# A change to a kernel

A Trainium2 kernel in Tile. Each change is traced through the code before it is run; then its result is given, and at the end why.

## The inputs

From the reference program:

~~~python
D_MODEL = 2048
BATCH = 1
SEQ = 256
DEPTH = 1
N_BRANCH = 4
BRANCH_W = D_MODEL // 4
FOX_HEADS = 8
FOX_HD = BRANCH_W // FOX_HEADS
Q_BLOCK = 128
CONV_W = BRANCH_W
CONV_K = 31
GLA_HEADS = 4
GLA_DK = BRANCH_W // 2
GLA_DV = BRANCH_W
GLA_HK = GLA_DK // GLA_HEADS
GLA_HV = GLA_DV // GLA_HEADS
GLA_RANK = 16
GLA_TEMP = 16.0
GLA_CHUNK = 16
POOL_GROUPS = 4
POOL_GW = BRANCH_W // POOL_GROUPS
POOL_WINDOWS = (2, 4, 8, 16)
D_FF = 5632
FFN_K = 3
EPS = 1e-6
IN_SIZES = (BRANCH_W, BRANCH_W, BRANCH_W, FOX_HEADS,
            2 * CONV_W,
            GLA_DK, GLA_DK, GLA_DV, GLA_RANK, GLA_DV,
            BRANCH_W,
            N_BRANCH * D_MODEL)
D_IN = sum(IN_SIZES)
kernel_name = "hybrid_fox_conformer_gla_pool_block"
_first_inputs = setup_inputs
_narrow_inputs = setup_inputs
~~~

The reference program's inputs, by name, type and shape:

~~~text
x: float32 [1, 256, 2048]
norm1_g: float32 [1, 2048]
w_in: float32 [1, 2048, 12824]
fox_fb: float32 [1, 8]
fox_qg: float32 [1, 64]
fox_kg: float32 [1, 64]
conv_dw: float32 [1, 31, 512]
conv_db: float32 [1, 512]
conv_ln_g: float32 [1, 512]
conv_ln_b: float32 [1, 512]
gla_wa: float32 [1, 16, 256]
gla_ba: float32 [1, 256]
gla_og: float32 [1, 512]
pool_w: float32 [1, 4, 128, 128]
pool_scale: float32 [1, 512]
gate_b: float32 [1, 8192]
w_branch: float32 [1, 4, 512, 2048]
w_out: float32 [1, 2048, 2048]
norm2_g: float32 [1, 2048]
ffn_up: float32 [1, 2048, 11264]
ffn_dw: float32 [1, 3, 11264]
ffn_db: float32 [1, 11264]
ffn_down: float32 [1, 5632, 2048]
~~~

## The kernel

This version passes the check below. Parts that the changes do not touch are left out, as marked.

~~~python
from contextlib import ExitStack
import numpy as np
import concourse.bass as bass
import concourse.tile as tile
from concourse import mybir
from concourse._compat import with_exitstack
F32 = mybir.dt.float32
F32R = mybir.dt.float32r
U8 = mybir.dt.uint8
AF = mybir.ActivationFunctionType
ALU = mybir.AluOpType
AX = mybir.AxisListType
PSUM = bass.MemoryType.PSUM
P = 128
S = 256
NT = 2
D = 2048
KT = D // P
BW = 512
NB = 4
DFF = 5632
NPAIR = DFF // BW
FH, FD = 8, 64
GH = 4
CK = 31
EPS = 1e-6
C_FOX, W_FOX = 0, 1544
C_CZ = 1544
C_GQ, C_GK = 2568, 2824
C_GV, W_GLA = 3080, 1040
C_PZ = 4120
C_GT = 4632
LEVELS = (64, 32, 16, 8, 4, 2, 1)
NEG = -1e30
LOAD = 4 * BW
WR = 3
DOWN = (3, 3, 2, 2, 1)
WINDOWS = (2, 4, 8, 16)
K_ID = 0
K_T = 128
K_TLO = K_T + 7 * 128
K_TUP = K_TLO + 128
K_M = K_TUP + 128
K_CB = K_M + 7 * 128
K_RC = K_CB + 256
K_SEL = K_RC + 64
K_MS = K_SEL + 1024
K_ALL = K_MS + 2
PAD = 32
V_N2 = 0
V_PS = V_N2 + 16
V_OG = V_PS + 4
V_LG = V_OG + 4
V_LB = V_LG + 4
V_CB = V_LB + 4
V_QG = V_CB + 4
V_KG = V_QG + 1
V_CW = V_KG + 1
V_FW = V_CW + 4 * CK
V_FB = V_FW + 3 * 88
V_ALL = V_FB + 88
VEC = dict(n2=V_N2, ps=V_PS, og=V_OG, lg=V_LG, lb=V_LB, cb=V_CB, qg=V_QG, kg=V_KG, cw=V_CW, fw=V_FW, fb=V_FB)
# ... lines 63 to 69 left out
        up = (t // h) % 2 == 1
# ... lines 71 to 87 left out
def layer(ctx, tc, a):
    nc = tc.nc
    V, A, T = nc.vector, nc.scalar, nc.tensor
    w_in = a["w_in"][0]
    w_out = a["w_out"][0]
    w_branch = a["w_branch"][0]
    ffn_up = a["ffn_up"][0]
    ffn_down = a["ffn_down"][0]
    cst = ctx.enter_context(tc.tile_pool(name="cst", bufs=1))
    ident = cst.tile([P, P], F32, name="ident")
    ones = cst.tile([P, P], F32, name="ones")
    warm = cst.tile([P, 1], F32, name="warm")
    vecT = cst.tile([P, V_ALL], F32, name="vecT")
    rstd = cst.tile([P, NT], F32, name="rstd")
    tri = cst.tile([P, P], F32, name="tri")
    rc = cst.tile([P, 64], F32, name="rc")
    cst.tile([P, PAD // 4], F32, name="pad")
    wp = ctx.enter_context(tc.tile_pool(name="wp", bufs=3))
    ap_ = ctx.enter_context(tc.tile_pool(name="act", bufs=4))
    accp = ctx.enter_context(tc.tile_pool(name="accp", bufs=4, space=PSUM))
    tpp = ctx.enter_context(tc.tile_pool(name="tpp", bufs=2, space=PSUM))
    mxp = ctx.enter_context(tc.tile_pool(name="mxp", bufs=2, space=PSUM))
    V.memset(ones, 1.0)
    A.activation(warm, ones[:, 0:1], AF.Sqrt)
    pw_ = mxp.tile([P, 512], F32, name="mx")
    for _ in range(11):
        T.matmul(pw_[:, :P], ones, ones, start=True, stop=True)
    bg = []
    credit = [0.0]
    def pump(ns):
        credit[0] += ns
        while bg and credit[0] > 0:
            try:
                credit[0] -= next(bg[0])
            except StopIteration:
                bg.pop(0)
        if not bg:
            credit[0] = 0.0
    later = []
    due = []
    steps = [0]
    mark = {}
    def after(n, engine, f):
        due.append((steps[0] + n, engine, f))
    def step(ns):
        steps[0] += 1
        for x in [x for x in due if x[0] <= steps[0]]:
            due.remove(x)
            with tc.issue_after(mark[x[1]].ins):
                x[2]()
        if later:
            f = later.pop(0)
            if f is not None:
                f()
        else:
            pump(ns)
    def flush():
        while later:
            step(0)
    def drain():
        while bg:
            for _ in bg[0]:
                pass
            bg.pop(0)
        credit[0] = 0.0
    def wtile(name, dt, ks, n, size, bufs=None):
        w = wp.tile([P, size], dt, name=name, bufs=bufs)
        return w[:, : ks * BW].rearrange("p (j n) -> p j n", j=ks)[:, :, :n]
    def units(src, c0, n, sizes, loads, rows):
        k0 = have = 0
        loads = list(loads)
        for ks in sizes:
            if k0 == have:
                m = loads.pop(0)
                raw = wtile("wr", F32, m, n, LOAD, WR)
                nc.sync.dma_start(
                    out=raw,
                    in_=src[k0 * P : (k0 + m) * P, c0 : c0 + n].rearrange(rows, p=P),
                )
                base, have = k0, k0 + m
            part = raw[:, k0 - base : k0 - base + ks]
            hi = wtile("wh", F32R, ks, n, 2 * BW)
            mark["A"] = A.copy(out=hi, in_=part)
            lo = wtile("wl", F32R, ks, n, 2 * BW)
            mark["V"] = V.tensor_tensor(out=lo, in0=part, in1=hi.bitcast(F32), op=ALU.subtract)
            yield k0, hi, lo
            k0 += ks
    def product(src, c0, n, stat, sizes=None, loads=None, tail=False, rows="(j p) n -> p j n"):
        nk = len(stat)
        acc = [accp.tile([P, 512], F32, name="acc") for _ in range(NT)]
        for k0, hi, lo in units(src, c0, n, sizes or [2] * (nk // 2), loads or [4] * (nk // 4), rows):
            ks = hi.shape[1]
            for ts in ((0,), (1,)) if tail and k0 + ks == nk else ((0, 1),):
                for j in range(ks):
                    xh, xl = stat[k0 + j]
                    for t in ts:
                        s = slice(t * P, (t + 1) * P)
                        o = acc[t][:, :n]
                        T.matmul(o, xh[:, s], hi[:, j], start=(k0 + j == 0), stop=False)
                        T.matmul(o, xl[:, s], hi[:, j], start=False, stop=False)
                for j in range(ks):
                    xh, _ = stat[k0 + j]
                    for t in ts:
                        s = slice(t * P, (t + 1) * P)
                        T.matmul(
                            acc[t][:, :n], xh[:, s], lo[:, j], start=False, stop=(k0 + j == nk - 1)
                        )
            step(1200.0)
        return acc
    def rsqrt(pool, ssq, n, scale, tag):
        v = pool.tile([P, n], F32, name=tag + "v", tag=tag + "v")
        V.tensor_scalar(v, ssq, scale, EPS, ALU.mult, ALU.add)
        r = pool.tile([P, n], F32, name=tag + "r", tag=tag + "r")
        A.activation(r, v, AF.Sqrt)
        V.reciprocal(out=r, in_=r)
        e = pool.tile([P, n], F32, name=tag + "e", tag=tag + "e")
        V.tensor_tensor(out=e, in0=v, in1=r, op=ALU.mult)
        V.tensor_tensor(out=e, in0=e, in1=r, op=ALU.mult)
        V.tensor_scalar(e, e, -0.5, 1.5, ALU.mult, ALU.add)
        V.tensor_tensor(out=r, in0=r, in1=e, op=ALU.mult)
        return r
    def split_out(hi, lo, src, scale=None):
        if scale is None:
            A.copy(out=hi, in_=src)
            V.tensor_tensor(out=lo, in0=src, in1=hi.bitcast(F32), op=ALU.subtract)
        else:
            A.activation(hi, src, AF.Identity, scale=scale)
            V.scalar_tensor_tensor(
                out=lo, in0=src, scalar=scale, in1=hi.bitcast(F32), op0=ALU.mult, op1=ALU.subtract
            )
    def act_tiles():
        return (
            ap_.tile([P, 4, S], F32R, name="ah", tag="ah"),
            ap_.tile([P, 4, S], F32R, name="al", tag="al"),
        )
    def transposed(get, scales=None, tiles=None):
        hi, lo = tiles or act_tiles()
        for b in range(2):
            pt = tpp.tile([P, 2, S], F32, name="pt")
            for i in range(2):
                for t in range(NT):
                    T.transpose(pt[:, i, t * P : (t + 1) * P], get(t, 2 * b + i), ident)
            if scales is None:
                split_out(hi[:, 2 * b : 2 * b + 2], lo[:, 2 * b : 2 * b + 2], pt)
            else:
                for i in range(2):
                    split_out(hi[:, 2 * b + i], lo[:, 2 * b + i], pt[:, i], scales[2 * b + i])
        return hi, lo
    def stationary(pairs):
        return [(hi[:, j], lo[:, j]) for hi, lo in pairs for j in range(4)]
    with ExitStack() as ph1:
        op_ = ph1.enter_context(tc.tile_pool(name="op", bufs=2))
        p1 = ph1.enter_context(tc.tile_pool(name="p1", bufs=1))
        gp = ph1.enter_context(tc.tile_pool(name="gp", bufs=5))
        y = p1.tile([P, NT, D], F32, name="y")
        n1g = p1.tile([P, 16], F32, name="n1g")
        A.dma_start(out=n1g, in_=a["n1T"])
        hT = [act_tiles() for _ in range(4)]
        hS = stationary(hT)
        xts = [gp.tile([P, 4, S], F32, name="gt") for _ in range(4)]
        sqs = p1.tile([P, 4, S], F32, name="sqs")
        def load_x(*halves):
            for c in halves:
                nc.sync.dma_start(
                    out=xts[c // 2][:, 2 * (c % 2) : 2 * (c % 2) + 2],
                    in_=a["xT"][:, 2 * c * S : (2 * c + 2) * S].rearrange("p (c t) -> p c t", t=S),
                )
        def make_h(*blocks):
            for c in blocks:
                q, i = c // 4, c % 4
                split_out(hT[q][0][:, i], hT[q][1][:, i], xts[q][:, i], n1g[:, c : c + 1])
        late = p1.tile([P, 1], F32, name="late")
        def make_ssq(q):
            if q == 0:
                V.tensor_scalar(late, hT[3][1][:, 3, 0:1].bitcast(F32), 0.0, 0.0, ALU.max, ALU.min)
                A.activation(sqs, xts[q], AF.Square, bias=late)
            else:
                sq = gp.tile([P, 4, S], F32, name="gt")
                A.activation(sq, xts[q], AF.Square, bias=late)
                V.tensor_tensor(out=sqs, in0=sqs, in1=sq, op=ALU.add)
        def make_rstd():
            sx = p1.tile([P, S], F32, name="sqx")
            V.tensor_reduce(out=sx, in_=sqs.rearrange("p c t -> p t c"), axis=AX.X, op=ALU.add)
            ps = mxp.tile([P, 512], F32, name="mx")
            for t in range(NT):
                T.matmul(ps[:, t : t + 1], sx[:, t * P : (t + 1) * P], ones[:, 0:1], start=True, stop=True)
            V.tensor_copy(out=rstd, in_=rsqrt(p1, ps[:, 0:NT], NT, 1.0 / D, "x"))
        def vec(name, i=0):
            return vecT[:, VEC[name] + i : VEC[name] + i + 1]
        def o_tiles():
            return (
                op_.tile([P, 4, S], F32R, name="oh", tag="oh"),
                op_.tile([P, 4, S], F32R, name="ol", tag="ol"),
            )
        def z_scaled(dst, acc, n=BW):
            for t in range(NT):
                A.activation(dst[:, t], acc[t][:, :n], AF.Identity, scale=rstd[:, t : t + 1])
        def z_tok(dst, c0, w, n):
            for b0 in range(0, w, n):
                m = min(n, w - b0)
                z_scaled(dst[:, :, b0 : b0 + m], product(w_in, c0 + b0, m, hS), m)
        def transposed_to(outs, src):
            def half(b):
                pt = tpp.tile([P, 2, S], F32, name="pt")
                for i in range(2):
                    for t in range(NT):
                        c = 2 * b + i
                        T.transpose(
                            pt[:, i, t * P : (t + 1) * P], src[:, t, c * P : (c + 1) * P], ident
                        )
                outs[b](pt)
            later.extend([None, lambda: half(0), lambda: half(1)])
        def gates(n):
            out = []
            for d in range(4):
                bias = gp.tile([P, BW], F32, name="gb", tag="gb", bufs=3)
                col = n * D + d * BW
                nc.sync.dma_start(
                    out=bias, in_=a["gate_b"][0:1, col : col + BW].partition_broadcast(P)
                )
                acc = product(w_in, C_GT + col, BW, hS)
                g = gp.tile([P, NT, BW], F32, name="gt")
                for t in range(NT):
                    V.scalar_tensor_tensor(
                        out=g[:, t], in0=acc[t], scalar=rstd[:, t : t + 1], in1=bias,
                        op0=ALU.mult, op1=ALU.add,
                    )
                A.activation(g, g, AF.Sigmoid)
                out.append(g)
            return out
        def branch(n, g, oT, first=False, done=None):
            st = stationary([oT])
            for d in range(4):
                acc = product(w_branch[n], d * BW, BW, st)
                for t in range(NT):
                    yd = y[:, t, d * BW : (d + 1) * BW]
                    if first:
                        V.tensor_tensor(out=yd, in0=acc[t], in1=g[d][:, t], op=ALU.mult)
                    else:
                        V.tensor_tensor(out=g[d][:, t], in0=acc[t], in1=g[d][:, t], op=ALU.mult)
                        V.tensor_tensor(out=yd, in0=yd, in1=g[d][:, t], op=ALU.add)
                if done is not None:
                    done(d)
        def bcast(ap, dim, n):
            ap = ap.unsqueeze(dim)
            shape = list(ap.shape)
            shape[dim] = n
            return ap.to_broadcast(shape)
        def pool_branch(pp, pw, sA, oT):
            s0, s1 = sA
            sm = pp.tile([P, 4, S], F32, name="pmix")
            for g in range(4):
                src, dst = (s0, s1)
                for i in range(g + 1):
                    sh = 1 << i
                    V.tensor_tensor(
                        out=dst[:, 16:], in0=src[:, g, 16:] if i == 0 else src[:, 16:],
                        in1=src[:, g, 16 - sh : 16 + S - sh] if i == 0 else src[:, 16 - sh : 16 + S - sh],
                        op=ALU.add,
                    )
                    src, dst = dst, (s1 if dst is not s1 else pool_tmp)
                    yield 340
                V.tensor_tensor(
                    out=sm[:, g, 0:16], in0=src[:, 16:32], in1=rc[:, 16 * g : 16 * g + 16], op=ALU.mult
                )
                V.tensor_tensor(
                    out=sm[:, g, 0:16], in0=sm[:, g, 0:16], in1=s0[:, g, 16:32], op=ALU.subtract
                )
                V.scalar_tensor_tensor(
                    out=sm[:, g, 16:], in0=src[:, 32:], scalar=1.0 / WINDOWS[g], in1=s0[:, g, 32:],
                    op0=ALU.mult, op1=ALU.subtract,
                )
                yield 600
            yield 2600
            for g in range(4):
                pm = mxp.tile([P, 512], F32, name="mx")
                T.matmul(pm[:, :S], pw[:, g], sm[:, g], start=True, stop=True)
                split_out(oT[0][:, g], oT[1][:, g], pm[:, :S], vec("ps", g))
                yield 1300
        def conv_branch(pp, up, oT):
            acc = pp.tile([P, 4, S], F32, name="cacc")
            for j in range(CK):
                for c in range(4):
                    if j == 0:
                        V.tensor_scalar(
                            acc[:, c], up[:, c, 0:S], vec("cw", c), vec("cb", c), ALU.mult, ALU.add
                        )
                    else:
                        V.scalar_tensor_tensor(
                            out=acc[:, c], in0=up[:, c, j : j + S], scalar=vec("cw", 4 * j + c),
                            in1=acc[:, c], op0=ALU.mult, op1=ALU.add,
                        )
                    yield 340
            nrm = pp.tile([P, NT, BW], F32, name="cnrm")
            for t in range(NT):
                pt = mxp.tile([P, 512], F32, name="mx")
                for c in range(4):
                    T.transpose(pt[:, c * P : (c + 1) * P], acc[:, c, t * P : (t + 1) * P], ident)
                st = pp.tile([P, 6], F32, name="cst6", bufs=2)
                V.bn_stats(out=st, in_=pt)
                mv = pp.tile([P, 2], F32, name="cmv", bufs=2)
                V.bn_aggr(out=mv, in_=st)
                r = rsqrt(pp, mv[:, 1:2], 1, 1.0, f"cv{t}")
                V.tensor_scalar(nrm[:, t], pt, mv[:, 0:1], r, ALU.subtract, ALU.mult)
                yield 2000
            for b in range(2):
                pt = mxp.tile([P, 512], F32, name="mx")
                ov = pp.tile([P, 2, S], F32, name="cov", bufs=2)
                for i in range(2):
                    c = 2 * b + i
                    for t in range(NT):
                        T.transpose(
                            pt[:, i * S + t * P : i * S + (t + 1) * P],
                            nrm[:, t, c * P : (c + 1) * P], ident,
                        )
                    A.activation(
                        ov[:, i], pt[:, i * S : (i + 1) * S], AF.Silu, bias=vec("lb", c), scale=vec("lg", c)
                    )
                split_out(oT[0][:, 2 * b : 2 * b + 2], oT[1][:, 2 * b : 2 * b + 2], ov)
                yield 700
        def logsig(pp, src, n, tag):
            e = pp.tile([P, n], F32, name=tag + "e")
            A.activation(e, src, AF.Abs)
            A.activation(e, e, AF.Exp, scale=-1.0)
            A.activation(e, e, AF.Ln, bias=1.0)
            return e
        def gla_branch(pp, zc, gqT, gkT, tms, msk, wab, oT):
            aug = pp.tile([32, S], F32, name="aug")
            V.memset(aug, 1.0)
            pa = mxp.tile([P, 512], F32, name="mx")
# ... lines 418 to 420 left out
            lh = pp.tile([P, NT, 256], F32R, name="lh")
            ll = pp.tile([P, NT, 256], F32R, name="ll")
            pl = mxp.tile([P, 512], F32, name="mx")
# ... lines 424 to 428 left out
            e = logsig(pp, pl, 512, "gl")
            la = pp.tile([P, 512], F32, name="la")
# ... lines 431 to 436 left out
            sr = pp.tile([P, NT, BW], F32, name="sr")
            A.activation(sr, zc[:, :, 528:1040], AF.Sigmoid)
            V.tensor_tensor(out=sr, in0=sr, in1=zc[:, :, 528:1040], op=ALU.mult)
            yield 1100
            go = pp.tile([P, NT, BW], F32, name="go")
            gss = pp.tile([P, NT * GH], F32, name="gss")
            X = pp.tile([P, 2, NT, 8, P], F32, name="gx")
            for dt in range(2):
                ds = slice(dt * P, (dt + 1) * P)
                for t in range(NT):
                    for b in range(2):
                        px = mxp.tile([P, 512], F32, name="mx")
# ... lines 449 to 475 left out
            at = pp.tile([P, 2, 4, P], F32, name="at")
            ao = pp.tile([P, 2, 2, P], F32, name="ao")
            for li in (7, 0, 1, 2, 3, 4, 5, 6):
                pss = [mxp.tile([P, 512], F32, name="mx") for _ in range(2)]
# ... lines 480 to 496 left out
            for h in range(2):
                hs = slice(h * 64, (h + 1) * 64)
                ps = mxp.tile([P, 512], F32, name="mx")
# ... lines 500 to 504 left out
            for dt in range(2):
                po = mxp.tile([P, 512], F32, name="mx")
# ... lines 507 to 534 left out
        def o_transposed(src, oT, scales=None):
            for b in range(2):
                pt = mxp.tile([P, 512], F32, name="mx")
# ... lines 538 to 554 left out
        def fox_branch(pp, za, fb, sel, cb, msel, oT):
            rq = pp.tile([P, NT * 16], F32, name="fss")
            for t in range(NT):
                sq = pp.tile([P, 1024], F32, name="fsq")
# ... lines 559 to 571 left out
            qs = pp.tile([P, 1], F32, name="fqs")
            V.tensor_scalar(qs, vec("qg"), vec("kg"), FD**-0.5, ALU.mult, ALU.mult)
            qkT = pp.tile([P, 4, 2, S], F32, name="fqk")
            for pr in range(4):
                pt = mxp.tile([P, 512], F32, name="mx")
# ... lines 577 to 585 left out
            lf = pp.tile([P, NT, 8], F32, name="flf")
# ... lines 587 to 589 left out
            e = logsig(pp, lff, 16, "fl")
            V.tensor_scalar(lff, lff, 0.0, None, ALU.min)
            V.tensor_tensor(out=lff, in0=lff, in1=e, op=ALU.subtract)
            nlf = pp.tile([P, NT, P], F32, name="fnl")
# ... lines 594 to 597 left out
            pc = mxp.tile([P, 512], F32, name="mx")
# ... lines 599 to 603 left out
            ct = pp.tile([P, NT * 8], F32, name="fct")
            V.tensor_copy(out=ct, in_=pc[:, 0:16])
            pn = mxp.tile([P, 512], F32, name="mx")
# ... lines 607 to 611 left out
            ch = pp.tile([P, S], F32R, name="fch")
            V.tensor_copy(out=ch, in_=pn[:, :S])
            cm = pp.tile([P, S], F32, name="fcm")
            V.tensor_scalar(cm, ch.bitcast(F32), msel[:, 1:2], None, ALU.mult)
            cr = pp.tile([P, S], F32R, name="fcr")
# ... lines 617 to 620 left out
            fo = pp.tile([P, NT, BW], F32, name="fo")
            for t in range(NT):
                w = P * (t + 1)
                nh = 4 // (t + 1)
                scs = [pp.tile([P, 4, S], F32, name="fsc", bufs=2) for _ in range(2)]
                for h2 in range(t + 1):
                    pss = [mxp.tile([P, 512], F32, name="mx") for _ in range(2)]
# ... lines 628 to 651 left out
                for hf in range(2):
                    sc = scs[hf]
                    mx = pp.tile([P, 4], F32, name="fmx", bufs=2)
                    V.tensor_reduce(out=mx, in_=sc[:, :, :w], axis=AX.X, op=ALU.max)
                    V.tensor_scalar(mx, mx, -1.0, None, ALU.mult)
                    sm = pp.tile([P, 4], F32, name="fsm", bufs=2)
# ... lines 658 to 664 left out
                    pT = pp.tile([P, NT, 4, P], F32, name="fpT", bufs=2)
                    for s_ in range(t + 1):
                        pt = mxp.tile([P, 512], F32, name="mx")
# ... lines 668 to 672 left out
                    po = mxp.tile([P, 512], F32, name="mx")
# ... lines 674 to 688 left out
        with tc.tile_pool(name="pDB", bufs=1) as pp:
            up = pp.tile([P, 4, CK - 1 + S], F32, name="up")
# ... lines 691 to 698 left out
            sg = gp.tile([P, NT, BW], F32, name="gt")
            def gate_evac():
                for t in range(NT):
                    A.activation(sg[:, t], acc[t], AF.Sigmoid, scale=rstd[:, t : t + 1])
            later += [lambda q=q: make_ssq(q) for q in range(4)] + [make_rstd, gate_evac]
# ... lines 704 to 708 left out
            for t in range(NT):
                V.scalar_tensor_tensor(
                    out=sg[:, t], in0=acca[t], scalar=rstd[:, t : t + 1], in1=sg[:, t],
                    op0=ALU.mult, op1=ALU.mult,
                )
            transposed_to(
                [lambda pt, b=b: A.copy(out=up[:, 2 * b : 2 * b + 2, CK - 1 :], in_=pt) for b in range(2)], sg
            )
            oB = o_tiles()
            later.append(lambda: bg.append(conv_branch(pp, up, oB)))
            pw = pp.tile([P, 4, P], F32, name="pw")
            nc.sync.dma_start(out=pw, in_=a["pool_w"][0].rearrange("g c d -> c g d"))
            s0 = pp.tile([P, 4, 16 + S], F32, name="s0")
            V.memset(s0[:, :, 0:16], 0.0)
            s1 = pp.tile([P, 16 + S], F32, name="s1")
            V.memset(s1[:, 0:16], 0.0)
            pool_tmp = pp.tile([P, 16 + S], F32, name="s2")
            V.memset(pool_tmp[:, 0:16], 0.0)
            zd = gp.tile([P, NT, BW], F32, name="gt")
            z_tok(zd, C_PZ, BW, BW)
            transposed_to(
                [lambda pt, b=b: A.copy(out=s0[:, 2 * b : 2 * b + 2, 16:], in_=pt) for b in range(2)], zd
            )
            oD = o_tiles()
            later.append(lambda: bg.insert(0, pool_branch(pp, pw, (s0, s1), oD)))
# ... lines 734 to 736 left out
        with tc.tile_pool(name="pC", bufs=1) as pp:
            stg = pp.tile([P, 2, NT, 8, P], F32, name="gx").rearrange("p d t l s -> p (d t l s)")[:, : 16 * P]
            A.dma_start(out=stg, in_=a["consts"][:, K_T : K_T + 16 * P])
            tms = pp.tile([P, 9 * P], F32R, name="tms")
            A.copy(out=tms, in_=stg[:, : 9 * P])
            msk = pp.tile([P, 7 * P], U8, name="msk")
            A.copy(out=msk, in_=stg[:, 9 * P :])
            wab = pp.tile([32, 256], F32, name="wab")
            A.dma_start(out=wab[0:16], in_=a["gla_wa"][0])
            A.dma_start(out=wab[16:17], in_=a["gla_ba"])
            gqT = pp.tile([P, 2, S], F32, name="gqT")
            gkT = pp.tile([P, 2, S], F32, name="gkT")
            zc = pp.tile([P, NT, W_GLA], F32, name="zc")
            zq = gp.tile([P, NT, BW], F32, name="gt")
# ... lines 751 to 764 left out
        with tc.tile_pool(name="pA", bufs=1) as pp:
            za = pp.tile([P, NT, W_FOX], F32, name="za")
            fb = pp.tile([P, 8], F32, name="fb")
            A.dma_start(out=fb, in_=a["fox_fb"].partition_broadcast(P))
            cb = pp.tile([P, S], F32, name="cb")
            A.dma_start(out=cb, in_=a["consts"][:, K_CB : K_CB + S])
            sst = pp.tile([P, 1024], F32, name="sst")
            A.dma_start(out=sst, in_=a["consts"][:, K_SEL : K_SEL + 1024])
            sel = pp.tile([P, 8, P], F32R, name="sel")
            A.copy(out=sel.rearrange("p h t -> p (h t)"), in_=sst)
            msel = pp.tile([P, 2], F32, name="msel")
# ... lines 776 to 781 left out
            g = gates(0)
            drain()
            yT = []
            branch(
                0, g, oA,
                done=lambda d: yT.append(
                    transposed(lambda t, i: y[:, t, (4 * d + i) * P : (4 * d + i + 1) * P])
                ),
            )
    hp = ctx.enter_context(tc.tile_pool(name="hp", bufs=4))
    p2 = ctx.enter_context(tc.tile_pool(name="p2", bufs=1))
    x2 = p2.tile([P, NT, D], F32, name="x2")
    nc.sync.dma_start(out=x2, in_=a["x"][0].rearrange("(t p) d -> p t d", p=P))
    yS = stationary(yT)
    h2S = []
    ss2 = p2.tile([P, NT, 4], F32, name="ss2")
    for d in range(4):
        acc = product(w_out, d * BW, BW, yS)
# ... lines 800 to 802 left out
        hi = hp.tile([P, 4, S], F32R, name="h2h", tag="h2h")
        lo = hp.tile([P, 4, S], F32R, name="h2l", tag="h2l")
        for b in range(2):
            pt = tpp.tile([P, 2, S], F32, name="pt")
            for i in range(2):
                c = 4 * d + 2 * b + i
                for t in range(NT):
                    T.transpose(pt[:, i, t * P : (t + 1) * P], x2[:, t, c * P : (c + 1) * P], ident)
            for i in range(2):
                c = 4 * d + 2 * b + i
                split_out(hi[:, 2 * b + i], lo[:, 2 * b + i], pt[:, i], vec("n2", c))
        h2S += stationary([(hi, lo)])
        for t in range(NT):
            sq = p2.tile([P, BW], F32, name="sq2", bufs=2)
# ... lines 817 to 819 left out
    s2 = p2.tile([P, NT], F32, name="s2s")
    V.tensor_reduce(out=s2, in_=ss2, axis=AX.X, op=ALU.add)
    rstd2 = rsqrt(p2, s2, NT, 1.0 / D, "x2")
    up_ = ctx.enter_context(tc.tile_pool(name="fu", bufs=2))
    scr = ctx.enter_context(tc.tile_pool(name="scr", bufs=2, space=bass.MemoryType.DRAM))
    def half(pair, is_v, u):
        n = (NPAIR if is_v else 0) + pair
        acc = product(ffn_up, n * BW, BW, h2S)
        pu = up_.tile([P, 4, NT, P], F32, name="pu")
        for t in range(NT):
            A.activation(
                pu[:, :, t], acc[t].rearrange("p (q x) -> p q x", q=4), AF.Identity, scale=rstd2[:, t : t + 1]
            )
        mem = scr.tile([P, 4 * NT * P], F32, name="mem")
        for q in range(4):
            A.dma_start(
                out=mem[32 * q : 32 * q + 32].rearrange("r (k c) -> k r c", k=4),
                in_=pu[:, q].rearrange("p t x -> p (t x)"),
            )
        pw = up_.tile([P, 4, NT, P], F32, name="pw")
        def fetch():
            A.dma_start(out=pw.rearrange("p k t x -> p (k t x)"), in_=mem)
        zt = up_.tile([P, 4, S], F32, name="zt", bufs=1)
        def turn():
            for t in range(NT):
                V.transpose(
                    out=zt[:, :, t * P : (t + 1) * P].rearrange("p j (k i) -> p j k i", k=4),
                    in_=pw[:, :, t].rearrange("p k (i j) -> p j k i", j=4),
                )
        def conv(c):
            ch = n * 4 + c
            A.activation(
                u[:, c], zt[:, c], AF.Identity, bias=vec("fb", ch), scale=vec("fw", 2 * 88 + ch)
            )
            for sh, tap in ((1, 1), (2, 0)):
                V.scalar_tensor_tensor(
                    out=u[:, c, sh:], in0=zt[:, c, : S - sh], scalar=vec("fw", tap * 88 + ch),
                    in1=u[:, c, sh:], op0=ALU.mult, op1=ALU.add,
                )
            if not is_v:
                A.activation(u[:, c], u[:, c], AF.Silu)
        after(6, "A", fetch)
        after(9, "V", turn)
        for c in range(4):
            after(10 + c, "V", lambda c=c: conv(c))
    def pair_up(pair):
        ua = up_.tile([P, 4, S], F32, name="ua")
        uv = up_.tile([P, 4, S], F32, name="uv")
        hi, lo = act_tiles()
        half(pair, False, ua)
        half(pair, True, uv)
        def glu():
            V.tensor_tensor(out=uv, in0=ua, in1=uv, op=ALU.mult)
            split_out(hi, lo, uv)
        after(14, "V", glu)
        return hi, lo
    out = a["out"][0].rearrange("(t p) d -> p t d", p=P)
    def down(pairs, tiles, last):
        st = stationary(tiles)
        w = ffn_down[pairs[0] * BW : (pairs[-1] + 1) * BW]
        for d in range(4):
            ds = slice(d * BW, (d + 1) * BW)
            acc = product(w, d * BW, BW, st, tail=last and d == 3, rows="(p j) n -> p j n")
            for t in range(NT):
                V.tensor_tensor(out=x2[:, t, ds], in0=acc[t], in1=x2[:, t, ds], op=ALU.add)
                if last:
                    nc.sync.dma_start(out=out[:, t, ds], in_=x2[:, t, ds])
# ... lines 887 to 891 left out
        tiles = []
# ... lines 893 to 898 left out
def feature_columns(inputs):
    cols = [inputs[n][0].reshape(-1, P) for n in ("norm2_g", "pool_scale", "gla_og", "conv_ln_g", "conv_ln_b", "conv_db")]
    cols += [np.tile(inputs[n][0], 2)[None] for n in ("fox_qg", "fox_kg")]
    cols += [inputs["conv_dw"][0].reshape(-1, P)]
    cols += [inputs[n][0].reshape(-1, P, 4).transpose(0, 2, 1).reshape(-1, P) for n in ("ffn_dw", "ffn_db")]
    return np.ascontiguousarray(np.concatenate(cols, axis=0).T)
_INS = [
# ... lines 906 to 909 left out
def kernel(**inputs):
# ... lines 911 to 919 left out
    for n, v in given.items():
        arrays[f"in_{n}"] = v
        args[n] = nc.dram_tensor(f"in_{n}", v.shape, mybir.dt.from_np(v.dtype), kind="ExternalInput").ap()
    args["out"] = nc.dram_tensor("out", (1, S, D), F32, kind="ExternalOutput").ap()
# ... lines 924 to 928 left out
~~~

## The check

Each version is built for the chip and then run in the instruction-level simulator with its race detector on. The run must end, and the outputs must be finite and agree with the reference within bounds. A version can fail by a data race, a semaphore race, a deadlock, NaN or inf, wrong values, a read of memory that it has not written, or a refusal by the build. The simulator fills memory that was never written with NaN and refuses most reads of bytes that still belong to an earlier tile. Tile gives a tile its slot at its first write; tiles of one tag take their slots in the order in which the code first writes them, while other ready work may be reordered; a deadlock over slots is found when the kernel is built.

## Change 1, to the kernel above

~~~diff
--- before.py
+++ after.py
@@ -153,8 +153,8 @@
     def wtile(name, dt, ks, n, size, bufs=None):
         w = wp.tile([P, size], dt, name=name, bufs=bufs)
         return w[:, : ks * BW].rearrange("p (j n) -> p j n", j=ks)[:, :, :n]
-    def units(src, c0, n, sizes, loads, rows):
-        k0 = have = 0
+    def units(src, c0, n, sizes, loads, k0=0):
+        have = k0
         loads = list(loads)
         for ks in sizes:
             if k0 == have:
@@ -162,7 +162,7 @@
                 raw = wtile("wr", F32, m, n, LOAD, WR)
                 nc.sync.dma_start(
                     out=raw,
-                    in_=src[k0 * P : (k0 + m) * P, c0 : c0 + n].rearrange(rows, p=P),
+                    in_=src[k0 * P : (k0 + m) * P, c0 : c0 + n].rearrange("(j p) n -> p j n", p=P),
                 )
                 base, have = k0, k0 + m
             part = raw[:, k0 - base : k0 - base + ks]
@@ -172,10 +172,9 @@
             mark["V"] = V.tensor_tensor(out=lo, in0=part, in1=hi.bitcast(F32), op=ALU.subtract)
             yield k0, hi, lo
             k0 += ks
-    def product(src, c0, n, stat, sizes=None, loads=None, tail=False, rows="(j p) n -> p j n"):
+    def multiply(acc, n, stat, groups, tail=False):
         nk = len(stat)
-        acc = [accp.tile([P, 512], F32, name="acc") for _ in range(NT)]
-        for k0, hi, lo in units(src, c0, n, sizes or [2] * (nk // 2), loads or [4] * (nk // 4), rows):
+        for k0, hi, lo in groups:
             ks = hi.shape[1]
             for ts in ((0,), (1,)) if tail and k0 + ks == nk else ((0, 1),):
                 for j in range(ks):
@@ -193,7 +192,52 @@
                             acc[t][:, :n], xh[:, s], lo[:, j], start=False, stop=(k0 + j == nk - 1)
                         )
             step(1200.0)
+    def acc_tiles():
+        return [accp.tile([P, 512], F32, name="acc") for _ in range(NT)]
+    def product(src, c0, n, stat, sizes=None, loads=None, tail=False):
+        nk = len(stat)
+        acc = acc_tiles()
+        multiply(acc, n, stat, units(src, c0, n, sizes or [2] * (nk // 2), loads or [4] * (nk // 4)), tail)
         return acc
+    def twin(src, c0s, n, stat, cut, done):
+        nk = len(stat)
+        accs = [acc_tiles() for _ in c0s]
+        for k0, k1 in ((0, cut), (cut, nk)):
+            for i, c0 in enumerate(c0s):
+                sizes = [2] * ((k1 - k0) // 2)
+                multiply(accs[i], n, stat, units(src, c0, n, sizes, [4] * ((k1 - k0) // 4), k0))
+                if k1 == nk:
+                    done(i, accs[i])
+    scr = ctx.enter_context(tc.tile_pool(name="scr", bufs=2, space=bass.MemoryType.DRAM))
+    def cols(ap):
+        return ap.rearrange("p (j q i) -> p j q i", q=4, i=32)
+    class Exchange:
+        def __init__(self, pool):
+            self.pool = pool
+            self.pu = pool.tile([P, 4, NT, 4, 32], F32, name="pu")
+        def put(self, t):
+            return self.pu[:, :, t].rearrange("p q j i -> p j q i")
+        def send(self):
+            self.mem = scr.tile([P, 4 * NT * P], F32, name="mem")
+            for q in range(4):
+                A.dma_start(
+                    out=self.mem[32 * q : 32 * q + 32].rearrange("r (k c) -> k r c", k=4),
+                    in_=self.pu[:, q].rearrange("p t j i -> p (t j i)"),
+                )
+        def fetch(self):
+            self.pw = self.pool.tile([P, 4, NT, 4, 32], F32, name="pw")
+            A.dma_start(out=self.pw.rearrange("p k t j i -> p (k t j i)"), in_=self.mem)
+        def turn(self, out):
+            for t in range(NT):
+                V.transpose(
+                    out=out[:, :, t * P : (t + 1) * P].rearrange("p j (k i) -> p j k i", k=4),
+                    in_=self.pw[:, :, t].rearrange("p k j i -> p j k i"),
+                )
+        def go(self, n_fetch, n_turn, out):
+            self.send()
+            after(n_fetch, "A", self.fetch)
+            after(n_turn, "V", lambda: self.turn(out))
+    xq = ctx.enter_context(tc.tile_pool(name="xq", bufs=1))
     def rsqrt(pool, ssq, n, scale, tag):
         v = pool.tile([P, n], F32, name=tag + "v", tag=tag + "v")
         V.tensor_scalar(v, ssq, scale, EPS, ALU.mult, ALU.add)
@@ -220,25 +264,12 @@
             ap_.tile([P, 4, S], F32R, name="ah", tag="ah"),
             ap_.tile([P, 4, S], F32R, name="al", tag="al"),
         )
-    def transposed(get, scales=None, tiles=None):
-        hi, lo = tiles or act_tiles()
-        for b in range(2):
-            pt = tpp.tile([P, 2, S], F32, name="pt")
-            for i in range(2):
-                for t in range(NT):
-                    T.transpose(pt[:, i, t * P : (t + 1) * P], get(t, 2 * b + i), ident)
-            if scales is None:
-                split_out(hi[:, 2 * b : 2 * b + 2], lo[:, 2 * b : 2 * b + 2], pt)
-            else:
-                for i in range(2):
-                    split_out(hi[:, 2 * b + i], lo[:, 2 * b + i], pt[:, i], scales[2 * b + i])
-        return hi, lo
     def stationary(pairs):
         return [(hi[:, j], lo[:, j]) for hi, lo in pairs for j in range(4)]
     with ExitStack() as ph1:
         op_ = ph1.enter_context(tc.tile_pool(name="op", bufs=2))
         p1 = ph1.enter_context(tc.tile_pool(name="p1", bufs=1))
-        gp = ph1.enter_context(tc.tile_pool(name="gp", bufs=5))
+        gp = ph1.enter_context(tc.tile_pool(name="gp", bufs=4))
         y = p1.tile([P, NT, D], F32, name="y")
         n1g = p1.tile([P, 16], F32, name="n1g")
         A.dma_start(out=n1g, in_=a["n1T"])
@@ -257,12 +288,12 @@
                 q, i = c // 4, c % 4
                 split_out(hT[q][0][:, i], hT[q][1][:, i], xts[q][:, i], n1g[:, c : c + 1])
         late = p1.tile([P, 1], F32, name="late")
-        def make_ssq(q):
+        def make_ssq(pp, q):
             if q == 0:
                 V.tensor_scalar(late, hT[3][1][:, 3, 0:1].bitcast(F32), 0.0, 0.0, ALU.max, ALU.min)
                 A.activation(sqs, xts[q], AF.Square, bias=late)
             else:
-                sq = gp.tile([P, 4, S], F32, name="gt")
+                sq = pp.tile([P, 4, S], F32, name="xsq")
                 A.activation(sq, xts[q], AF.Square, bias=late)
                 V.tensor_tensor(out=sqs, in0=sqs, in1=sq, op=ALU.add)
         def make_rstd():
@@ -297,9 +328,9 @@
                         )
                 outs[b](pt)
             later.extend([None, lambda: half(0), lambda: half(1)])
-        def gates(n):
-            out = []
-            for d in range(4):
+        def gates(n, ds=range(4)):
+            out = {}
+            for d in ds:
                 bias = gp.tile([P, BW], F32, name="gb", tag="gb", bufs=3)
                 col = n * D + d * BW
                 nc.sync.dma_start(
@@ -313,11 +344,11 @@
                         op0=ALU.mult, op1=ALU.add,
                     )
                 A.activation(g, g, AF.Sigmoid)
-                out.append(g)
+                out[d] = g
             return out
         def branch(n, g, oT, first=False, done=None):
             st = stationary([oT])
-            for d in range(4):
+            for d in g:
                 acc = product(w_branch[n], d * BW, BW, st)
                 for t in range(NT):
                     yd = y[:, t, d * BW : (d + 1) * BW]
@@ -325,9 +356,14 @@
                         V.tensor_tensor(out=yd, in0=acc[t], in1=g[d][:, t], op=ALU.mult)
                     else:
                         V.tensor_tensor(out=g[d][:, t], in0=acc[t], in1=g[d][:, t], op=ALU.mult)
-                        V.tensor_tensor(out=yd, in0=yd, in1=g[d][:, t], op=ALU.add)
+                        if done is None:
+                            V.tensor_tensor(out=yd, in0=yd, in1=g[d][:, t], op=ALU.add)
+                        else:
+                            if t == 0:
+                                ex = Exchange(xq)
+                            V.tensor_tensor(out=ex.put(t), in0=cols(yd), in1=cols(g[d][:, t]), op=ALU.add)
                 if done is not None:
-                    done(d)
+                    done(ex)
         def bcast(ap, dim, n):
             ap = ap.unsqueeze(dim)
             shape = list(ap.shape)
@@ -405,8 +441,7 @@
                     )
                 split_out(oT[0][:, 2 * b : 2 * b + 2], oT[1][:, 2 * b : 2 * b + 2], ov)
                 yield 700
-        def logsig(pp, src, n, tag):
-            e = pp.tile([P, n], F32, name=tag + "e")
+        def logsig(e, src):
             A.activation(e, src, AF.Abs)
             A.activation(e, e, AF.Exp, scale=-1.0)
             A.activation(e, e, AF.Ln, bias=1.0)
@@ -426,7 +461,8 @@
                     pl[:, t * 256 : (t + 1) * 256], aug[0:17, t * P : (t + 1) * P], wab[0:17],
                     start=True, stop=True,
                 )
-            e = logsig(pp, pl, 512, "gl")
+            go = pp.tile([P, NT, BW], F32, name="go")
+            e = logsig(go[:, 0], pl)
             la = pp.tile([P, 512], F32, name="la")
             V.tensor_scalar(la, pl, 0.0, 1.0 / 16.0, ALU.min, ALU.mult)
             V.scalar_tensor_tensor(
@@ -434,11 +470,10 @@
             )
             split_out(lh.rearrange("p t d -> p (t d)"), ll.rearrange("p t d -> p (t d)"), la)
             yield 5200
-            sr = pp.tile([P, NT, BW], F32, name="sr")
-            A.activation(sr, zc[:, :, 528:1040], AF.Sigmoid)
-            V.tensor_tensor(out=sr, in0=sr, in1=zc[:, :, 528:1040], op=ALU.mult)
+            sr = zc[:, :, 528:1040]
+            A.activation(go, sr, AF.Sigmoid)
+            V.tensor_tensor(out=sr, in0=go, in1=sr, op=ALU.mult)
             yield 1100
-            go = pp.tile([P, NT, BW], F32, name="go")
             gss = pp.tile([P, NT * GH], F32, name="gss")
             X = pp.tile([P, 2, NT, 8, P], F32, name="gx")
             for dt in range(2):
@@ -554,8 +589,9 @@
                 yield 700
         def fox_branch(pp, za, fb, sel, cb, msel, oT):
             rq = pp.tile([P, NT * 16], F32, name="fss")
-            for t in range(NT):
-                sq = pp.tile([P, 1024], F32, name="fsq")
+            fo = pp.tile([P, NT, BW], F32, name="fo")
+            for t in range(NT):
+                sq = fo.rearrange("p t c -> p (t c)")
                 A.activation(sq, za[:, t, 0:1024], AF.Square)
                 V.tensor_reduce(
                     out=rq[:, t * 16 : (t + 1) * 16], in_=sq.rearrange("p (h d) -> p h d", d=FD),
@@ -587,7 +623,7 @@
             for t in range(NT):
                 V.tensor_tensor(out=lf[:, t], in0=za[:, t, 1536:1544], in1=fb, op=ALU.add)
             lff = lf.rearrange("p t h -> p (t h)")
-            e = logsig(pp, lff, 16, "fl")
+            e = logsig(pp.tile([P, 16], F32, name="fle"), lff)
             V.tensor_scalar(lff, lff, 0.0, None, ALU.min)
             V.tensor_tensor(out=lff, in0=lff, in1=e, op=ALU.subtract)
             nlf = pp.tile([P, NT, P], F32, name="fnl")
@@ -618,7 +654,6 @@
                 out=cr, in0=pn[:, :S], scalar=msel[:, 0:1], in1=cm, op0=ALU.mult, op1=ALU.add
             )
             yield 1200
-            fo = pp.tile([P, NT, BW], F32, name="fo")
             for t in range(NT):
                 w = P * (t + 1)
                 nh = 4 // (t + 1)
@@ -696,26 +731,23 @@
             ]
             acc = product(w_in, C_CZ + BW, BW, hS, sizes=(1, 1) + (2,) * 7, loads=(1, 1) + (2,) * 7)
             flush()
-            sg = gp.tile([P, NT, BW], F32, name="gt")
+            sg = pp.tile([P, NT, BW], F32, name="sg")
             def gate_evac():
                 for t in range(NT):
                     A.activation(sg[:, t], acc[t], AF.Sigmoid, scale=rstd[:, t : t + 1])
-            later += [lambda q=q: make_ssq(q) for q in range(4)] + [make_rstd, gate_evac]
+                    A.activation(sg[:, t], sg[:, t], AF.Identity, scale=rstd[:, t : t + 1])
+            later += [lambda q=q: make_ssq(pp, q) for q in range(4)] + [make_rstd, gate_evac]
             acca = product(w_in, C_CZ, BW, hS)
             nc.sync.dma_start(out=ident, in_=a["consts"][:, K_ID : K_ID + P])
             nc.sync.dma_start(out=vecT, in_=a["vecs"])
             nc.sync.dma_start(out=tri, in_=a["consts"][:, K_TUP : K_TUP + P])
             nc.sync.dma_start(out=rc, in_=a["consts"][:, K_RC : K_RC + 64])
-            for t in range(NT):
-                V.scalar_tensor_tensor(
-                    out=sg[:, t], in0=acca[t], scalar=rstd[:, t : t + 1], in1=sg[:, t],
-                    op0=ALU.mult, op1=ALU.mult,
-                )
-            transposed_to(
-                [lambda pt, b=b: A.copy(out=up[:, 2 * b : 2 * b + 2, CK - 1 :], in_=pt) for b in range(2)], sg
-            )
+            ex = Exchange(xq)
+            for t in range(NT):
+                V.tensor_tensor(out=ex.put(t), in0=cols(acca[t]), in1=cols(sg[:, t]), op=ALU.mult)
+            ex.go(5, 7, up[:, :, CK - 1 :])
             oB = o_tiles()
-            later.append(lambda: bg.append(conv_branch(pp, up, oB)))
+            after(7, "V", lambda: bg.append(conv_branch(pp, up, oB)))
             pw = pp.tile([P, 4, P], F32, name="pw")
             nc.sync.dma_start(out=pw, in_=a["pool_w"][0].rearrange("g c d -> c g d"))
             s0 = pp.tile([P, 4, 16 + S], F32, name="s0")
@@ -724,13 +756,13 @@
             V.memset(s1[:, 0:16], 0.0)
             pool_tmp = pp.tile([P, 16 + S], F32, name="s2")
             V.memset(pool_tmp[:, 0:16], 0.0)
-            zd = gp.tile([P, NT, BW], F32, name="gt")
-            z_tok(zd, C_PZ, BW, BW)
-            transposed_to(
-                [lambda pt, b=b: A.copy(out=s0[:, 2 * b : 2 * b + 2, 16:], in_=pt) for b in range(2)], zd
-            )
+            ex = Exchange(xq)
+            acc = product(w_in, C_PZ, BW, hS)
+            for t in range(NT):
+                A.activation(ex.put(t), cols(acc[t]), AF.Identity, scale=rstd[:, t : t + 1])
+            ex.go(5, 7, s0[:, :, 16:])
             oD = o_tiles()
-            later.append(lambda: bg.insert(0, pool_branch(pp, pw, (s0, s1), oD)))
+            after(7, "V", lambda: bg.insert(0, pool_branch(pp, pw, (s0, s1), oD)))
             g = gates(3)
             branch(3, g, oD, first=True)
             drain()
@@ -768,7 +800,7 @@
             A.dma_start(out=fb, in_=a["fox_fb"].partition_broadcast(P))
             cb = pp.tile([P, S], F32, name="cb")
             A.dma_start(out=cb, in_=a["consts"][:, K_CB : K_CB + S])
-            sst = pp.tile([P, 1024], F32, name="sst")
+            sst = pp.tile([P, 4, S], F32, name="fsc", bufs=2).rearrange("p h t -> p (h t)")
             A.dma_start(out=sst, in_=a["consts"][:, K_SEL : K_SEL + 1024])
             sel = pp.tile([P, 8, P], F32R, name="sel")
             A.copy(out=sel.rearrange("p h t -> p (h t)"), in_=sst)
@@ -779,73 +811,58 @@
             bg.append(fox_branch(pp, za, fb, sel, cb, msel, oA))
             g = gates(2)
             branch(2, g, oC)
-            g = gates(0)
+            g = gates(0, (0, 1))
             drain()
             yT = []
-            branch(
-                0, g, oA,
-                done=lambda d: yT.append(
-                    transposed(lambda t, i: y[:, t, (4 * d + i) * P : (4 * d + i + 1) * P])
-                ),
-            )
+            def y_done(ex):
+                hi, lo = act_tiles()
+                yT.append((hi, lo))
+                yt = xq.tile([P, 4, S], F32, name="yt")
+                ex.go(5, 7, yt)
+                after(8, "V", lambda: split_out(hi, lo, yt))
+            branch(0, g, oA, done=y_done)
+            branch(0, gates(0, (2, 3)), oA, done=y_done)
     hp = ctx.enter_context(tc.tile_pool(name="hp", bufs=4))
     p2 = ctx.enter_context(tc.tile_pool(name="p2", bufs=1))
     x2 = p2.tile([P, NT, D], F32, name="x2")
     nc.sync.dma_start(out=x2, in_=a["x"][0].rearrange("(t p) d -> p t d", p=P))
     yS = stationary(yT)
-    h2S = []
+    up_ = ctx.enter_context(tc.tile_pool(name="fu", bufs=2))
+    h2 = []
     ss2 = p2.tile([P, NT, 4], F32, name="ss2")
-    for d in range(4):
-        acc = product(w_out, d * BW, BW, yS)
+    def out_done(d, acc):
+        ex = Exchange(up_)
         for t in range(NT):
             xd = x2[:, t, d * BW : (d + 1) * BW]
             V.tensor_tensor(out=xd, in0=acc[t], in1=xd, op=ALU.add)
+            A.copy(out=ex.put(t), in_=cols(xd))
         hi = hp.tile([P, 4, S], F32R, name="h2h", tag="h2h")
         lo = hp.tile([P, 4, S], F32R, name="h2l", tag="h2l")
-        for b in range(2):
-            pt = tpp.tile([P, 2, S], F32, name="pt")
-            for i in range(2):
-                c = 4 * d + 2 * b + i
-                for t in range(NT):
-                    T.transpose(pt[:, i, t * P : (t + 1) * P], x2[:, t, c * P : (c + 1) * P], ident)
-            for i in range(2):
-                c = 4 * d + 2 * b + i
-                split_out(hi[:, 2 * b + i], lo[:, 2 * b + i], pt[:, i], vec("n2", c))
-        h2S += stationary([(hi, lo)])
+        h2.append((hi, lo))
+        xt = up_.tile([P, 4, S], F32, name="zt", bufs=1)
+        ex.go(5, 7, xt)
+        def scaled():
+            for i in range(4):
+                split_out(hi[:, i], lo[:, i], xt[:, i], vec("n2", 4 * d + i))
+        after(8, "V", scaled)
         for t in range(NT):
             sq = p2.tile([P, BW], F32, name="sq2", bufs=2)
             A.activation(
                 sq, x2[:, t, d * BW : (d + 1) * BW], AF.Square, accum_out=ss2[:, t, d : d + 1]
             )
+    twin(w_out, (0, BW), BW, yS, 8, out_done)
+    for d in (2, 3):
+        out_done(d, product(w_out, d * BW, BW, yS))
+    h2S = stationary(h2)
     s2 = p2.tile([P, NT], F32, name="s2s")
     V.tensor_reduce(out=s2, in_=ss2, axis=AX.X, op=ALU.add)
     rstd2 = rsqrt(p2, s2, NT, 1.0 / D, "x2")
-    up_ = ctx.enter_context(tc.tile_pool(name="fu", bufs=2))
-    scr = ctx.enter_context(tc.tile_pool(name="scr", bufs=2, space=bass.MemoryType.DRAM))
-    def half(pair, is_v, u):
+    def half(pair, is_v, u, acc):
         n = (NPAIR if is_v else 0) + pair
-        acc = product(ffn_up, n * BW, BW, h2S)
-        pu = up_.tile([P, 4, NT, P], F32, name="pu")
+        ex = Exchange(up_)
         for t in range(NT):
-            A.activation(
-                pu[:, :, t], acc[t].rearrange("p (q x) -> p q x", q=4), AF.Identity, scale=rstd2[:, t : t + 1]
-            )
-        mem = scr.tile([P, 4 * NT * P], F32, name="mem")
-        for q in range(4):
-            A.dma_start(
-                out=mem[32 * q : 32 * q + 32].rearrange("r (k c) -> k r c", k=4),
-                in_=pu[:, q].rearrange("p t x -> p (t x)"),
-            )
-        pw = up_.tile([P, 4, NT, P], F32, name="pw")
-        def fetch():
-            A.dma_start(out=pw.rearrange("p k t x -> p (k t x)"), in_=mem)
+            A.activation(ex.put(t), cols(acc[t]), AF.Identity, scale=rstd2[:, t : t + 1])
         zt = up_.tile([P, 4, S], F32, name="zt", bufs=1)
-        def turn():
-            for t in range(NT):
-                V.transpose(
-                    out=zt[:, :, t * P : (t + 1) * P].rearrange("p j (k i) -> p j k i", k=4),
-                    in_=pw[:, :, t].rearrange("p k (i j) -> p j k i", j=4),
-                )
         def conv(c):
             ch = n * 4 + c
             A.activation(
@@ -858,16 +875,20 @@
                 )
             if not is_v:
                 A.activation(u[:, c], u[:, c], AF.Silu)
-        after(6, "A", fetch)
-        after(9, "V", turn)
+        ex.go(6, 9, zt)
         for c in range(4):
             after(10 + c, "V", lambda c=c: conv(c))
     def pair_up(pair):
         ua = up_.tile([P, 4, S], F32, name="ua")
         uv = up_.tile([P, 4, S], F32, name="uv")
         hi, lo = act_tiles()
-        half(pair, False, ua)
-        half(pair, True, uv)
+        us = (ua, uv)
+        c0s = [(is_v * NPAIR + pair) * BW for is_v in range(2)]
+        if pair == 0:
+            twin(ffn_up, c0s, BW, h2S, 12, lambda i, acc: half(pair, i, us[i], acc))
+        else:
+            for i in range(2):
+                half(pair, i, us[i], product(ffn_up, c0s[i], BW, h2S))
         def glu():
             V.tensor_tensor(out=uv, in0=ua, in1=uv, op=ALU.mult)
             split_out(hi, lo, uv)
@@ -879,7 +900,7 @@
         w = ffn_down[pairs[0] * BW : (pairs[-1] + 1) * BW]
         for d in range(4):
             ds = slice(d * BW, (d + 1) * BW)
-            acc = product(w, d * BW, BW, st, tail=last and d == 3, rows="(p j) n -> p j n")
+            acc = product(w, d * BW, BW, st, tail=last and d == 3)
             for t in range(NT):
                 V.tensor_tensor(out=x2[:, t, ds], in0=acc[t], in1=x2[:, t, ds], op=ALU.add)
                 if last:
@@ -899,8 +920,7 @@
 def feature_columns(inputs):
     cols = [inputs[n][0].reshape(-1, P) for n in ("norm2_g", "pool_scale", "gla_og", "conv_ln_g", "conv_ln_b", "conv_db")]
     cols += [np.tile(inputs[n][0], 2)[None] for n in ("fox_qg", "fox_kg")]
-    cols += [inputs["conv_dw"][0].reshape(-1, P)]
-    cols += [inputs[n][0].reshape(-1, P, 4).transpose(0, 2, 1).reshape(-1, P) for n in ("ffn_dw", "ffn_db")]
+    cols += [inputs[n][0].reshape(-1, P) for n in ("conv_dw", "ffn_dw", "ffn_db")]
     return np.ascontiguousarray(np.concatenate(cols, axis=0).T)
 _INS = [
     "x", "norm1_g", "w_in", "fox_fb", "fox_qg", "fox_kg", "conv_dw", "conv_db", "conv_ln_g", "conv_ln_b",
~~~

### Trace

**Step 1. The hunks in order.**
- `units` gains `k0`, loses `rows`; `product` splits into `multiply`, `acc_tiles`, `product`; `twin` holds four `acc` banks.
- `Exchange`: tags `pu`, `pw`, DRAM `mem` (bufs 2), pool `xq` (bufs 1).
- `transposed` goes; `gp` drops to 4 buffers.
- `make_ssq` takes scratch `xsq` from the block pool.
- `gates`/`branch` work over a dict; with `done`, the last sum goes into `pu`, not `y`.
- `logsig` takes its target; `go` becomes scratch and `sr` a view of `zc`; `fo` serves as `sq`.
- Conv and pool inputs go through `Exchange`; `sst` shares tag `fsc`.
- Gates 0 are split in two; `yT`, `h2` are written by delayed callbacks.
- `half` takes `acc`; pair 0 uses `twin`.
- `ffn_dw`, `ffn_db` columns and `ffn_down` rows lose the interleaved order.

**Step 2. Is the exchange a true transpose?** `cols` maps column `j*128+q*32+i` to `[j,q,i]`, and `put(t)` views `pu[q,t,j,i]` the same way. `send` takes partition `32k+r` of slice q to row `32q+r`, block k, with 2·4·32 = 256 columns. `fetch` restores `[k,t,j,i]`. `turn` transposes each 32×32 block (r,i), so output partition `32q+i`, group j, column `t*128+32k+r` holds the input at token `t*128+32k+r`, channel `j*128+32q+i`. First trip (j=k=0) and last (j=k=3) agree. Channels are now in natural order, so `reshape(-1, P)` gives row `tap*88 + ch`, matching `vec("fw", tap * 88 + ch)`, and `ffn_down` must be read as `"(j p) n -> p j n"`, which `units` now does. The layouts are consistent.

**Step 3. Operand legality.** `V.tensor_tensor(out=ex.put(t), in0=cols(acca[t]), in1=cols(sg[:, t]))` has one PSUM input and three free dimensions. All SBUF exchange operands have dim 0 as the partitions. Destinations `up[:, :, CK - 1 :]` and `s0[:, :, 16:]` are 256 wide, element aligned. DMAs touch only SBUF and DRAM.

**Step 4. The conv gate.** `gate_evac` now yields `sigmoid(rstd*b)*rstd`, later multiplied by the raw `acca`: algebraically the same. Is it traced before use? `later` holds six entries and the `acca` product has eight steps. `make_rstd` precedes it in the list. Closed.

**Step 5. Are conv and pool inputs traced before their consumers?** With s the step after `acca`: fetch at s+5, turn at s+7, `bg.append` at s+7 but later in `due`. The pool product takes s+1..s+8; its turn comes at s+15, then `bg.insert`. `pool_branch` costs 5800+2600+5200 = 13600 ns at 1200 per step, about 12 steps, ending near s+27. `gates(3)` ends at s+40, so `oD` is traced before `branch(3, ...)` reads it. `drain` completes the conv.

**Step 6. Are the `yT` tiles traced before `twin` reads them?** Let s precede branch 0. For d=0, two steps, then split at s+10. For d=1, split at s+12. `gates(0, (2, 3))` takes s+5..s+20. d=2 ends at s+22, split due at s+30; d=3 ends at s+24, split due at s+32. `twin` with `cut` 8 spends four steps on each of two accumulators over k 0–7, s+25..s+32, and step s+32 runs the last split before k=8 is multiplied. The margin is exactly zero, but `x[0] <= steps[0]` includes equality, so it suffices.

**Step 7. The act slots.** `yT[0]` is first written at s+10 while all four `ah` slots belong to `hT`, still read by gates 2 and 3 up to s+20. Can that lock? The split waits for `hT[0]`'s readers. Those matmuls need weights, `acc` banks and, for evacuation, `gt` and `gb` slots; none need `yt`. `turn` of d=1 waits for `yt`, freed by that split; `fetch` of d=2 waits for `pw`. Writing `pu` for d=3 waits on `send` of d=2. `issue_after` adds edges only to an earlier mark. No cycle forms; the delay costs time only.

**Step 8. `h2` for `ffn_up`.** Continuing: `out_done(0)` after s+36, scaled at s+44; `out_done(1)` after s+40, scaled s+48; d=2 after s+48, scaled s+56; d=3 after s+56, scaled s+64. `twin` with `cut` 12 runs s+57..s+62 and s+63..s+68 over k 0–11; k=12 follows s+68. `h2[2]` is needed at k=8, beyond s+56. Every read follows its write. `ss2` is filled inside each `out_done` before `s2`.

**Step 9. Pair 0 and the single `zt`.** The halves now end two steps apart, at s+70 and s+72. Turn 0 is at s+79, conv 0 at s+80..83; turn 1 at s+81, conv 1 at s+82..85. Thus turn 1 is traced before conv 0's last reads of `zt`, with bufs=1. Its slot must wait for the release that depends on all of conv 0. Conv 0 reads its own `zt`, writes `ua`, and waits on marks from weight splits; those serve the next `ffn_up` work, independent of turn 1. Other ready work may pass turn 1, so this resolves without a cycle. `glu` at s+86 follows conv 1.

**Step 10. PSUM accumulation.** `start=(k0 + j == 0)` fires once per accumulator; k 8 or 12 resumes without it. The Trainium skill says of PSUM that such a start clears bits over its own bank only; each `acc` tile is 2 KiB, so the interleaved group keeps its sums. Four tiles fit `accp`.

**Step 11. Scratch sharing.** `e` in `go[:, 0]` is consumed into `la` before `A.activation(go, sr, ...)`. `sr` in place is elementwise. `fo` is reduced before reuse. `sst` is copied to `sel`; scores queue for its slot. Later uses in `gla_branch` and `fox_branch` are partly left out. `gp` at 4: `xsq`, `sg`, `zd` have left it, and gates hold four.

**Step 12. Space, phase 1, bytes.** Constants 3968, `wp` 49152, `act` 32768, `xq` 12288, `op` 16384, `p1` 21696, `gp` 22528: 158784. The Trainium skill's SBUF page gives about 208 KiB usable, about 212,800, leaving about 54,000. Block `pC`: `gx` 16384, `tms` 4608, `msk` 896, `wab` 1024, `gqT`/`gkT` 4096, `zc` 8320, `aug` 1024, `lh`/`ll`/`la` 6144, `go` 4096, `gss` 32, `at` 4096, `ao` 2048: 52768, and 96 for a possible small `rsqrt`. It fits by about 1.2 KiB on printed tiles. Block `pA` is unchanged in total: +12288 −4096 −4096 −4096 = 0. `pDB` is near 38 KiB. Phase 2 is near 184 KiB.

**Step 13. Weighing.** No printed line yields a fault. The riskiest new access is the read of `yT[2]`, `yT[3]` in `twin`, closed by the eight steps before `cut` and the `<=` in `step`. Remaining doubt lies in the tight `pC` space and the slot waits of steps 7 and 9. The forecast is a pass.

Verdict before the run: it passes the check (chance of passing: 82 in 100).

### Result

The version passed the check.

## Why change 1 passed

A near version read memory that it had not written, or went out of bounds:

~~~text
RuntimeError: Attempt to read data for sbuf tensor ah_5382 (id: 770) accessed memory that's potentially conflicting with
  - ah_112 (line 264, id: 15)
~~~

From that version to this one:

~~~diff
--- before.py
+++ after.py
@@ -329,7 +329,7 @@
                 outs[b](pt)
             later.extend([None, lambda: half(0), lambda: half(1)])
-        def gates(n):
-            out = []
-            for d in range(4):
+        def gates(n, ds=range(4)):
+            out = {}
+            for d in ds:
                 bias = gp.tile([P, BW], F32, name="gb", tag="gb", bufs=3)
                 col = n * D + d * BW
@@ -345,9 +345,9 @@
                     )
                 A.activation(g, g, AF.Sigmoid)
-                out.append(g)
+                out[d] = g
             return out
         def branch(n, g, oT, first=False, done=None):
             st = stationary([oT])
-            for d in range(4):
+            for d in g:
                 acc = product(w_branch[n], d * BW, BW, st)
                 for t in range(NT):
@@ -812,5 +812,5 @@
             g = gates(2)
             branch(2, g, oC)
-            g = gates(0)
+            g = gates(0, (0, 1))
             drain()
             yT = []
@@ -822,4 +822,5 @@
                 after(8, "V", lambda: split_out(hi, lo, yt))
             branch(0, g, oA, done=y_done)
+            branch(0, gates(0, (2, 3)), oA, done=y_done)
     hp = ctx.enter_context(tc.tile_pool(name="hp", bufs=4))
     p2 = ctx.enter_context(tc.tile_pool(name="p2", bufs=1))
@@ -850,5 +851,5 @@
                 sq, x2[:, t, d * BW : (d + 1) * BW], AF.Square, accum_out=ss2[:, t, d : d + 1]
             )
-    twin(w_out, (0, BW), BW, yS, 12, out_done)
+    twin(w_out, (0, BW), BW, yS, 8, out_done)
     for d in (2, 3):
         out_done(d, product(w_out, d * BW, BW, yS))
~~~

The easiest place to break is the `twin` on `w_out`: delayed callbacks fill the `yT` tiles (`after(8, "V", lambda: split_out(hi, lo, yt))`), and nothing ties a matmul to a write not yet traced.

Take s steps before branch 0. A branch product is two steps, so the first two splits are due at s+10 and s+12. `gates(0, (2, 3))` then takes sixteen steps; d=2 and d=3 end at s+22 and s+24, with splits due at s+30 and s+32. `twin` starts after s+24. With cut 8, both accumulators spend four steps on k 0–7, which need only `yT[0]` and `yT[1]`. `yT[2]` is first read after s+32 and `yT[3]` (k=12) after s+34, so each has two steps to spare.

In the near version all four gates come first. Branch 0 ends at s+8, and `twin` reads `yT[0]` at once, before its split at s+10. That fits the message: a read of `ah_5382` meets `ah_112`, the older tile still there. Which `yT` tile 5382 is, is likely `yT[0]`; the message does not say.

Splitting the gates alone would not do: with cut 12, `yT[2]` would be read after s+28, before s+30 (not run). The rule comes from the code (`step`, `after`) and the check's text.

On a chip. No chip run of this version is shown, and a pass in the simulator leaves that open.

The trace in hindsight. Step 6 decided it, and step 13 named the right access. One statement in step 6 is false: "The margin is exactly zero". It weighs the split at s+32 against k=8, but that split fills `yT[3]`, first read at k=12 after s+34; `yT[2]`, due at s+30, is the one read after s+32. Both margins are two steps, so step 13's "and the `<=` in `step`" is not what closes it.

The pass settles, for build and simulator, the open doubts of steps 7 and 9 (waits on `ah` and the single `zt`) and the roughly 1.2 KiB left in `pC`. Step 12's sum and step 11 leaned on left-out lines of `gla_branch` and `fox_branch`.

To carry over. When a tile is filled by a callback delayed by a count of steps, count the steps to the first read of each tile, by its own k, and check that the write is traced earlier; moving work between producer and reader or changing a cut can shift the steps to the first read.
